# A change to a kernel

A Trainium2 kernel in Tile for eight cores. Each change is traced through the code before it is run; then its result is given, and at the end why.

## The inputs

From the reference program:

~~~python
D_MODEL = 1024
BATCH = 1
SEQ = 256
DEPTH = 1
GRID_W = 64
CTX_LEN = 256
EPS = 1e-6
RET_HEADS = 4
RET_QK_DIM = 256
RET_V_DIM = 512
RET_CHUNK = 128
ATTN_HEADS = 8
ATTN_KV_HEADS = 2
ATTN_HEAD_DIM = 128
Q_BLOCK = 128
ROPE_THETA = 10000.0
N_EXPERTS = 32
TOP_K = 4
EXPERT_FF = 1024
SWIGLU_LIMIT = 7.0
SWIGLU_ALPHA = 1.702
RET_QK_W = RET_HEADS * RET_QK_DIM
RET_V_W = RET_HEADS * RET_V_DIM
ATTN_Q_W = ATTN_HEADS * ATTN_HEAD_DIM
ATTN_KV_W = ATTN_KV_HEADS * ATTN_HEAD_DIM
IN_SIZES = (RET_QK_W, RET_QK_W, RET_V_W, RET_V_W, ATTN_Q_W, ATTN_KV_W, ATTN_KV_W, D_MODEL, D_MODEL)
IN_WIDTH = sum(IN_SIZES)
kernel_name = 'hybrid_retention_gqa_moe_diffusion_block'
_drawn_inputs = setup_float32
def setup_float32(seed: int = 0) -> dict:
    key = jax.random.key(0)
    ks = jax.random.split(key, 24)
    f32 = jnp.float32
    def nrm(k, shape, scale):
        return jax.random.normal(k, shape, f32) * scale
    base = -np.log1p(-2.0 ** (-5.0 - np.arange(RET_HEADS)))
    raw = jnp.asarray(np.log(np.expm1(base)).astype(np.float32))
    return {
        'x': nrm(ks[0], (BATCH, SEQ, D_MODEL), 1.0),
        'c': nrm(ks[1], (BATCH, D_MODEL), 1.0),
        'ctx': nrm(ks[2], (BATCH, CTX_LEN, D_MODEL), 1.0),
        'c_ctx': nrm(ks[3], (D_MODEL,), 1.0),
        'norm1': 1.0 + nrm(ks[4], (DEPTH, D_MODEL), 0.01),
        'norm2': 1.0 + nrm(ks[5], (DEPTH, D_MODEL), 0.01),
        'w_ada': nrm(ks[6], (DEPTH, D_MODEL, 6 * D_MODEL), 0.5 * D_MODEL ** -0.5),
        'b_ada': nrm(ks[7], (DEPTH, 6 * D_MODEL), 0.01),
        'w_in': nrm(ks[8], (DEPTH, D_MODEL, IN_WIDTH), D_MODEL ** -0.5),
        'ret_decay_f': raw + nrm(ks[9], (DEPTH, RET_HEADS), 0.05),
        'ret_decay_b': raw + nrm(ks[10], (DEPTH, RET_HEADS), 0.05),
        'attn_q_norm': 1.0 + nrm(ks[11], (DEPTH, ATTN_HEAD_DIM), 0.01),
        'attn_k_norm': 1.0 + nrm(ks[12], (DEPTH, ATTN_HEAD_DIM), 0.01),
        'w_ret_o': nrm(ks[13], (DEPTH, RET_V_W, D_MODEL), RET_V_W ** -0.5),
        'w_attn_o': nrm(ks[14], (DEPTH, ATTN_Q_W, D_MODEL), ATTN_Q_W ** -0.5),
        'w_out': nrm(ks[15], (DEPTH, D_MODEL, D_MODEL), D_MODEL ** -0.5),
        'w_router': nrm(ks[16], (DEPTH, D_MODEL, N_EXPERTS), D_MODEL ** -0.5),
        'b_router': nrm(ks[17], (DEPTH, N_EXPERTS), 0.01),
        'w_exp_in': nrm(ks[18], (DEPTH, N_EXPERTS, D_MODEL, 2 * EXPERT_FF), D_MODEL ** -0.5),
        'b_exp_in': nrm(ks[19], (DEPTH, N_EXPERTS, 2 * EXPERT_FF), 0.01),
        'w_exp_out': nrm(ks[20], (DEPTH, N_EXPERTS, EXPERT_FF, D_MODEL), EXPERT_FF ** -0.5),
        'b_exp_out': nrm(ks[21], (DEPTH, N_EXPERTS, D_MODEL), 0.01),
    }
def setup_float32(seed=0):
    import zlib
    import numpy as np
    out = dict(_drawn_inputs(seed))
    spreads = {}
    factors = {'norm1': 7.471,
     'norm2': 3.955,
     'b_ada': 3.001,
     'attn_q_norm': 8.0,
     'attn_k_norm': 8.0,
     'b_router': 21.897,
     'b_exp_in': 21.419,
     'b_exp_out': 64.0}
    for name, (base, spread) in spreads.items():
        noise = np.random.default_rng([zlib.crc32(name.encode()), seed]).standard_normal(out[name].shape)
        drawn = base * np.exp(spread * noise) if base else spread * noise
        out[name] = __import__('jax').numpy.asarray(drawn.astype(out[name].dtype))
    for name, factor in factors.items():
        out[name] = (out[name] * factor).astype(out[name].dtype)
    return out
def setup_inputs():
    return {k: jnp.asarray(v).astype(jnp.bfloat16) for k, v in setup_float32(0).items()}
~~~

## The kernel

This version passes the check below. Parts that the changes do not touch are left out, as marked.

~~~python
import math
import numpy as np
import ml_dtypes
import concourse.bass as bass
from concourse import mybir
BF = mybir.dt.bfloat16
F32 = mybir.dt.float32
AF = mybir.ActivationFunctionType
OP = mybir.AluOpType
AX = mybir.AxisListType
ET = mybir.EngineType
G8 = [list(range(8))]
EIGHT = ("core_a", "core_b", "hbm")
EPS = 1e-6
CAP = 64
def input_shard_spec():
    return {
# ... lines 18 to 24 stand in the diff
        "ret_decay_f": (None, ("core_a", "core_b")),
        "ret_decay_b": (None, ("core_a", "core_b")),
    }
def _consts():
    ident = np.eye(128)
    k = np.arange(128)
    p64 = np.zeros((128, 128)); p64[k, k ^ 64] = 1
    p32 = np.zeros((128, 128)); p32[k, k ^ 32] = 1
    upper = (k[:, None] < k[None, :]).astype(np.float64)
    f64 = 10000.0 ** (-np.arange(64) / 64.0)
    f32 = 10000.0 ** (-np.arange(32) / 32.0)
    fr = f64[k % 64]
    sg = np.where(k < 64, -1.0, 1.0)
    rows = np.arange(4); cols = np.arange(64)
    cR = np.cos(fr[:, None] * rows); sR = sg[:, None] * np.sin(fr[:, None] * rows)
    cC = np.cos(fr[:, None] * cols); sC = sg[:, None] * np.sin(fr[:, None] * cols)
    fa = f32[k % 32]
    sga = np.where((k % 64) < 32, -1.0, 1.0)
    iota = np.broadcast_to(np.arange(64)[None, :], (128, 64))
    b = np.concatenate([ident, p64, p32, upper, iota, cR, sR, cC, sC], axis=1)
    return b.astype(ml_dtypes.bfloat16)
def _rope_attn():
# ... lines 47 to 52 left out
    cr = np.where(top, np.cos(f * r), 1.0); cc = np.where(top, 1.0, np.cos(f * c))
    sr = np.where(top, sg * np.sin(f * r), sg); sc = np.where(top, 1.0, np.sin(f * c))
    return np.concatenate([cr, cc, sr, sc], axis=1).astype(np.float32)
C_ID, C_P64, C_P32, C_UP, C_IO = 0, 128, 256, 384, 512
C_CR, C_SR, C_CC, C_SC, C_END = 576, 580, 584, 648, 712
def kernel(tc, ins, outs):
    nc = tc.nc
    pe, act, dve, pool, sp = nc.tensor, nc.scalar, nc.vector, nc.gpsimd, nc.sync
    pid = nc.sync.partition_id()
    pidv = nc.vector.partition_id()
    consts = nc.inline_tensor(_consts(), name="kconst")
    rconst = nc.inline_tensor(_rope_attn(), name="rconst")
    x_d, ctx_d = ins["x"][0], ins["ctx"][0]
    wada, wi = ins["w_ada"][0], ins["w_in"][0]
    def evac_eng(i):
        return dve if i % 2 == 0 else act
    def copy(i, out, in_):
        if i % 2 == 0:
            dve.tensor_copy(out=out, in_=in_)
        else:
            act.copy(out=out, in_=in_)
    def affine(i, out, in_, scale, bias):
        if i % 2 == 0:
            dve.tensor_scalar(out=out, in0=in_, scalar1=scale, scalar2=bias, op0=OP.mult, op1=OP.add)
        else:
            act.activation(out=out, in_=in_, func=AF.Identity, scale=scale, bias=bias)
    def allgather(o, i, pat, stream):
        with tc.collective(replica_groups=G8, shared_outs=[o], sems=1, stream=stream) as cc:
            inc = cc.remote_dma_broadcast_einops(o, i, remote_sem=cc.sems[0], repeat=pat)
            cc.wait_inc(cc.sems[0], inc, acquire=[o])
    kp = tc.alloc_tile_pool(name="keep", bufs=1)
    wp = tc.alloc_tile_pool(name="wexp", bufs=1)
    lt = tc.alloc_tile_pool(name="late", bufs=1)
    ap_ = tc.alloc_tile_pool(name="attn", bufs=1, side="right")
    pp = tc.alloc_tile_pool(name="ps1", bufs=8, space=bass.MemoryType.PSUM)
    def ps(shape, dt=F32):
        return pp.tile(shape, dt, tag="p", name="p")
    def small(shape, name, dt=F32):
        return ap_.tile(shape, dt, name=name)
    def T(shape, name, tag, dt=F32, bufs=1):
        return ap_.tile(shape, dt, name=name, tag=tag, bufs=bufs)
    EU = [(e, u) for e in range(4) for u in range(3)]
    wt = {}
    def load_unit(e, u, pl, tag, ks=range(8), hold=False):
# ... lines 97 to 101 left out
        if (e, u) == (3, 2):
            for n in range(2):
                for k in range(0, 8, 2):
                    sp.dma_start(out=t[:, k * 1024:(k + 2) * 1024].rearrange("p (k f) -> p k f", k=2)[:, :, n * 512:(n + 1) * 512],
                                 in_=ins["w_exp_out"][0, e, k * 128:(k + 2) * 128, n * 512:(n + 1) * 512].rearrange(
                                     "(k p) f -> p k f", p=128))
            return
        for k in ks:
            if u < 2:
                src = ins["w_exp_in"][0, e, k * 128:(k + 1) * 128, :].rearrange("p (g h f) -> p g h f", g=2, h=2)[:, :, u, :]
                sp.dma_start(out=t[:, k * 1024:(k + 1) * 1024].rearrange("p (g f) -> p g f", g=2), in_=src)
            else:
                sp.dma_start(out=t[:, k * 1024:(k + 1) * 1024], in_=ins["w_exp_out"][0, e, k * 128:(k + 1) * 128, :])
# ... lines 115 to 123 left out
    act.add_instruction(mybir.InstLoadActFuncSet(name=nc.get_next_instruction_name(), act_func_set_id=6, engine=ET.Activation, ins=[], outs=[]))
# ... lines 125 to 128 left out
    cst = lt.tile([128, C_END], BF, name="cst")
    xs = ap_.tile([128, 4, 1024], BF, name="xs", tag="xs")
    n1 = ap_.tile([8, 128], BF, name="n1")
    sp.dma_start(out=cs[:, 0, :], in_=ins["c"][0, :].rearrange("(p k) -> p k", p=128))
    act.dma_start(out=cs[:, 1, :], in_=ins["c_ctx"][:].rearrange("(p k) -> p k", p=128))
    sp.dma_start(out=xs[:, 0:2, :], in_=ctx_d[:, :].rearrange("(t p) f -> p t f", p=128))
    sp.dma_start(out=dec[:, 0:1], in_=ins["ret_decay_f"][0, :].partition_broadcast(128))
    act.dma_start(out=dec[:, 1:2], in_=ins["ret_decay_b"][0, :].partition_broadcast(128))
    sp.dma_start(out=wa1[:], in_=wada[:, bass.ds(pid * 256, 256)].rearrange("(p k) f -> p k f", p=128))
    sp.dma_start(out=ba1[:], in_=ins["b_ada"][0, bass.ds(pid * 256, 256)].rearrange("(m p) -> p m", p=128))
    act.dma_start(out=cst[:], in_=consts[:, :])
    sp.dma_start(out=xs[:, 2:4, :], in_=x_d[:, :].rearrange("(t p) f -> p t f", p=128))
    sp.dma_start(out=n1[:], in_=ins["norm1"][0, :].rearrange("(k p) -> k p", p=128))
    wr = lt.tile([128, 8, 32], BF, name="wr")
    sp.dma_start(out=wr[:], in_=ins["w_router"][0].rearrange("(k p) f -> p k f", p=128))
    brb = lt.tile([128, 32], BF, name="brb")
# ... lines 145 to 152 stand in the diff
    act.dma_start(out=qkn[:, 1:2], in_=ins["attn_k_norm"][0, :].rearrange("(p o) -> p o", o=1))
    act.dma_start(out=rca[:], in_=rconst[:, :])
    ident = cst[:, C_ID:C_ID + 128]
    epst = kp.tile([128, 1], F32, name="epst")
    lsc = small([128, 1], "lsc")
    ones_b = lt.tile([128, 128], BF, name="ones_b")
    onesf2 = lt.tile([128, 128], F32, name="onesf2")
    ones_f = onesf2[0:1, :]
    idk = kp.tile([128, 128], BF, name="idk")
    identf = lt.tile([128, 128], F32, name="identf")
    p32f = ap_.tile([128, 128], F32, name="p32f")
    dve.memset(epst[:], EPS)
    dve.memset(lsc[:], math.log(1.0 / 16.0))
    dve.memset(ones_b[:], 1.0)
    wz = lt.tile([128, 512], BF, name="wz")
    dve.memset(wz[:], 0.0)
    def warm(n):
        o = ps([128, 512])
        for _ in range(n):
            pe.matmul(o[:], lhsT=wz[:, 0:128], rhs=wz[:], start=True, stop=True)
    warm(11)
    dve.memset(onesf2[:], 1.0)
# ... lines 175 to 178 left out
    for kt in range(2):
        df = T([128, 256], f"df{kt}", "df", F32, 2)
        db = T([128, 256], f"db{kt}", "db", F32, 2)
        dve.tensor_scalar(out=df[:], in0=io[:], scalar1=256.0 - kt * 128, scalar2=None, op0=OP.add)
        dve.tensor_scalar(out=db[:], in0=io[:], scalar1=-1.0, scalar2=256.0 + kt * 128, op0=OP.mult, op1=OP.add)
        dfb.append((df, db))
# ... lines 185 to 200 left out
    pm = ps([128, 2, 2, 2])
# ... lines 202 to 204 left out
    warm(13)
    m1 = small([128, 2, 2], "m1")
    m1h = small([128, 2, 2], "m1h")
    dve.tensor_tensor(out=m1h[:], in0=pm[:, :, 0, :], in1=ba1[:].unsqueeze(2).broadcast_to([128, 2, 2]), op=OP.add)
    dve.tensor_tensor(out=m1[:], in0=pm[:, :, 1, :], in1=m1h[:], op=OP.add)
    pool.tensor_copy(out=identf[:], in_=ident)
    pool.tensor_copy(out=idk[:], in_=ident)
    pool.tensor_copy(out=p32f[:], in_=cst[:, C_P32:C_P32 + 128])
    m1a = small([128, 8, 4], "m1a")
    allgather(m1a[:], m1[:].rearrange("p a b -> p (a b)"), "R p f -> S p R f", "mod1")
    wv = ap_.tile([128, 8, 384], BF, name="wv", tag="wv")
    dve.memset(wv[:, 0, 0:1], 0.0)
    for kt, (df, db) in enumerate(dfb):
        dve.tensor_tensor(out=D[:, kt, :], in0=df[:], in1=db[:], op=OP.add)
    def wload(name, off, w, tile_=None, c0=0):
        t = tile_ if tile_ is not None else ap_.tile([128, 8, w], BF, name=name, tag=name)
        sp.dma_start(out=t[:, :, c0:c0 + w], in_=wi[:, bass.ds(off, w)].rearrange("(k p) f -> p k f", p=128))
        return t
    head = pid // 2
    wload("wv", 2048 + pid * 256, 256, wv, 0)
    wload("wva", 7424 + (pid // 4) * 128, 128, wv, 256)
    wka = wload("wka", 7168 + (pid // 4) * 128, 128)
    wqa = wload("wqa", 6144 + pid * 128, 128)
    wk = wload("wk", 1024 + head * 256, 256)
    wq = wload("wq", head * 256, 256)
    wg = wload("wg", 4096 + pid * 256, 256)
    wgr = wload("wgr", 7680 + pid * 128, 128)
    wga = wload("wga", 8704 + pid * 128, 128)
    wro = lt.tile([128, 2, 1024], BF, name="wro", tag="wro")
    sp.dma_start(out=wro[:], in_=ins["w_ret_o"][0].rearrange("(p a) f -> p a f", a=2))
    wao = lt.tile([128, 1024], BF, name="wao", tag="wao")
    sp.dma_start(out=wao[:], in_=ins["w_attn_o"][0])
    wou = lt.tile([128, 8, 128], BF, name="wou")
    sp.dma_start(out=wou[:], in_=ins["w_out"][0].rearrange("(k p) f -> p k f", p=128))
# ... lines 239 to 263 left out
    def transposes(v):
        for k2 in range(4):
            pt = pts[v, k2] = ps([128, 2, 256])
# ... lines 267 to 273 left out
    n1T = ps([128, 8], BF)
# ... lines 275 to 277 left out
    dve.scalar_tensor_tensor(out=a1[:], in0=m1v[:, 8:16, :], scalar=1.0,
                             in1=n1T[:].unsqueeze(2).broadcast_to([128, 8, 2]), op0=OP.add, op1=OP.mult)
    hfs = {}
    def mod_f32(eng, v, k2):
        hf = hfs[v, k2] = T([128, 2, 256], "hf", ("hf0", "hf1", "hf2", "kan", "sg", "s2", "rn", "rn")[v * 4 + k2], F32, 1 + (v * 4 + k2 > 5))
        for kk in (k2 * 2, k2 * 2 + 1):
            src, sca, bia = pts[v, k2][:, kk % 2, :], a1[:, kk, 1 - v:2 - v], m1v[:, kk, 1 - v:2 - v]
            if eng is dve:
                dve.tensor_scalar(out=hf[:, kk % 2, :], in0=src, scalar1=sca, scalar2=bia, op0=OP.mult, op1=OP.add)
            else:
                act.activation(out=hf[:, kk % 2, :], in_=src, func=AF.Identity, scale=sca, bias=bia)
    def mod_hi(eng, v, k2):
        dst = hT[:, k2 * 2:k2 * 2 + 2, v * 256:v * 256 + 256]
        (eng.copy if eng is act else eng.tensor_copy)(out=dst, in_=hfs[v, k2][:])
# ... lines 292 to 314 left out
    for dst, c0 in ((cA, 0), (sA, 68)):
        pool.tensor_tensor(out=dst[:].rearrange("p (r c) -> p r c", r=4),
                           in0=rca[:, c0:c0 + 4].unsqueeze(2).broadcast_to([128, 4, 64]),
                           in1=rca[:, c0 + 4:c0 + 68].unsqueeze(1).broadcast_to([128, 4, 64]), op=OP.mult)
    xo = lt.tile([128, 2, 128], F32, name="xo")
    dve.tensor_copy(out=xo[:], in_=xs[:, 2:4, bass.ds(pidv * 128, 128)])
    wa2 = ap_.tile([128, 8, 512], BF, name="wa2", tag="xs")
    ba2 = ap_.tile([128, 4], BF, name="ba2")
    sp.dma_start(out=wa2[:], in_=wada[:, bass.ds(2048 + pid * 512, 512)].rearrange("(p k) f -> p k f", p=128))
    sp.dma_start(out=ba2[:], in_=ins["b_ada"][0, bass.ds(2048 + pid * 512, 512)].rearrange("(m p) -> p m", p=128))
# ... lines 325 to 330 left out
    def proj(w, m0, cols, step=1):
        o = ps([128, 256])[:]
# ... lines 333 to 335 left out
    def proj2(w, cols, o):
        for i, h in enumerate((hT, hL)):
# ... lines 338 to 340 left out
    def vproj(t, eng):
        o = ps([128, 384])
        for k in range(8):
            pe.matmul(o[:], lhsT=hT[:, k, t * 128:(t + 1) * 128], rhs=wv[:, k, :], start=k == 0, stop=k == 7)
        (eng.copy if eng is act else eng.tensor_copy)(out=v[:, t, :], in_=o[:])
# ... lines 346 to 353 left out
    def qknorm(s2, o, n, col, outt):
        pn = ps([128, n])
        pe.matmul(pn[:], lhsT=onesf2[:], rhs=s2[:], start=True, stop=True)
# ... lines 357 to 359 left out
    def rope_attn(src, dst):
        pr = ps([128, 256])
# ... lines 362 to 366 left out
        dve.tensor_tensor(out=dst, in0=t1[:], in1=t2[:], op=OP.add)
    kT = T([128, 2, 512], "kT", "kT", BF)
    qT = T([128, 2, 256], "qT", "qT", BF)
    def xproj(w, a):
        o = proj(w, a * 128, X)
        r = T([128, 256], "kr", "kr", BF, 4)
        act.copy(out=r[:], in_=o)
        return r
    def rope_ret(src, dst, a):
        pr = ps([128, 256])
# ... lines 377 to 379 left out
        if a == 0:
            c = cst[:, C_CR:C_CR + 4].unsqueeze(2).broadcast_to([128, 4, 64])
            s = cst[:, C_SR:C_SR + 4].unsqueeze(2).broadcast_to([128, 4, 64])
        else:
            c = cst[:, C_CC:C_CC + 64].unsqueeze(1).broadcast_to([128, 4, 64])
            s = cst[:, C_SC:C_SC + 64].unsqueeze(1).broadcast_to([128, 4, 64])
# ... lines 386 to 388 left out
        dve.tensor_tensor(out=dst, in0=t1[:], in1=t2[:], op=OP.add)
    vproj(0, dve)
    vproj(1, dve)
    for a in range(2):
        act.copy(out=kT[:, a, 0:256], in_=proj(wk, a * 128, C))
    ok = ps([128, 512])
# ... lines 395 to 397 left out
    for kt in range(2):
        df = T([128, 256], f"dg{kt}", "df", F32, 2)
        db = T([128, 256], f"dh{kt}", "db", F32, 2)
        dve.tensor_scalar(out=df[:], in0=io[:], scalar1=-128.0 * kt, scalar2=0.0, op0=OP.add, op1=OP.max)
        dve.tensor_scalar(out=db[:], in0=io[:], scalar1=-128.0 * kt, scalar2=0.0, op0=OP.add, op1=OP.min)
        dve.tensor_scalar(out=df[:], in0=df[:], scalar1=nlg[:, 0:1], scalar2=None, op0=OP.mult)
        dve.scalar_tensor_tensor(out=df[:], in0=db[:], scalar=lg[:, 1:2], in1=df[:], op0=OP.mult, op1=OP.add)
        act.activation(out=D[:, 2 + kt, :], in_=df[:], func=AF.Exp, bias=lsc[:])
    oq = ps([128, 256])
# ... lines 407 to 429 left out
    def ret_scores(kt):
        o = ps([128, 256])
# ... lines 432 to 434 left out
    def scores(qt):
        o = ps([128, 512])
# ... lines 437 to 451 left out
    def ptrans(qt, Pb):
        pt = ps([128, 4, 128], BF)
        for kt in range(4):
            pe.transpose(pt[:, kt, :], Pb[:, kt * 128:(kt + 1) * 128], ident)
        act.copy(out=PT[:, :, qt * 128:(qt + 1) * 128], in_=pt[:])
# ... lines 457 to 471 left out
    oT = ps([128, 2, 256])
# ... lines 473 to 478 left out
    pm2 = ps([128, 4, 2])
# ... lines 480 to 483 left out
    pq = ps([128, 2])
# ... lines 485 to 488 left out
    oa = ps([128, 256])
# ... lines 490 to 493 left out
    RA = [lt.tile([128, 8, 256], BF, name=f"RA{a}", tag=f"RA{a}") for a in range(2)]
    PR = lt.tile([128, 8, 2, 128], BF, name="PR", tag="RA2")
    PA = T([128, 8, 2, 128], "PA", "wk", BF)
    act.copy(out=pay[:, 2, :], in_=oa[:])
# ... lines 498 to 503 left out
    for t in range(2):
        for n in range(2):
            o = ps([128, 512])
            pe.matmul(o[:], lhsT=pay[:, 2, t * 128:(t + 1) * 128], rhs=wao[:, n * 512:(n + 1) * 512], start=True, stop=True)
            copy(n, part(PA, t, n), o[:].rearrange("p (s f) -> p s f", s=4))
    sqa = ap_.tile([128, 8, 2], F32, name="sqa", tag="hL")
    with tc.collective(replica_groups=G8, shared_outs=[sqa[:], RA[1][:]], sems=2, stream="sq") as cc:
        i0 = cc.remote_dma_broadcast_einops(sqa[:], sq1[:], remote_sem=cc.sems[0], repeat="R p f -> S p R f")
        i1 = cc.remote_dma_broadcast_einops(RA[1][:], PA[:].rearrange("p s t f -> p s (t f)"), remote_sem=cc.sems[1],
                                            rearrange="R p S f -> S p R f")
        cc.wait_inc(cc.sems[0], i0, acquire=[sqa[:]])
        cc.wait_inc(cc.sems[1], i1, acquire=[RA[1][:]])
    load_unit(*EU[3], wp, "u3", range(3, 5), hold=True)
    prs = {}
    for t in range(2):
        for n in range(2):
            o = prs[t, n] = ps([128, 512])
# ... lines 521 to 525 left out
    base = (pidv // 2) * 2
    dve.tensor_tensor(out=sqs[:].unsqueeze(1), in0=sqa[:, bass.ds(base, 1), :], in1=sqa[:, bass.ds(base + 1, 1), :], op=OP.add)
    m2 = small([128, 4], "m2")
    dve.tensor_tensor(out=m2[:], in0=pm2[:, :, 0], in1=ba2[:], op=OP.add)
    dve.tensor_tensor(out=m2[:], in0=m2[:], in1=pm2[:, :, 1], op=OP.add)
# ... lines 531 to 541 left out
    with tc.collective(replica_groups=G8, shared_outs=[m2a[:], RA[0][:]], sems=2, stream="ra") as cc:
        i0 = cc.remote_dma_broadcast_einops(m2a[:], m2[:], remote_sem=cc.sems[0], repeat="R p f -> S p R f")
        i1 = cc.remote_dma_broadcast_einops(RA[0][:], PR[:].rearrange("p s t f -> p s (t f)"), remote_sem=cc.sems[1],
                                            rearrange="R p S f -> S p R f")
        cc.wait_inc(cc.sems[0], i0, acquire=[m2a[:]])
        cc.wait_inc(cc.sems[1], i1, acquire=[RA[0][:]])
    pxo = ps([128, 2, 128])
    for t in range(2):
        pe.transpose(pxo[:, t, :], xo[:, t, :], identf[:])
    xoT = lt.tile([128, 256], F32, name="xoT")
    act.copy(out=xoT[:], in_=pxo[:].rearrange("p t f -> p (t f)"))
    n2T = ps([128, 8], BF)
    pe.transpose(n2T[:], n2[:], ident[0:8, 0:8])
    sgr = lt.tile([128, 256], F32, name="sgr", tag="sgr")
    sga = lt.tile([128, 256], F32, name="sga")
    for o, dst in zip(pgs, (sgr, sga)):
        sigmoid(dst[:], o)
    ap_.release()
    wp2 = tc.alloc_tile_pool(name="wexp2", bufs=1, side="right", reuse_waits="tile")
    kq = tc.alloc_tile_pool(name="keep2", bufs=1, side="right", reuse_waits="tile")
    b1 = kq.tile([128, 2048], BF, name="b1")
    sel = kq.tile([128, 4, CAP], BF, name="sel")
    pool.memset(b1[:], 0.0)
    pool.memset(sel[:], 0.0)
    for e in range(4):
        pool.memset(sel[32 * e:32 * e + 1, e, :], 1.0)
        sp.dma_start(out=b1[32 * e:32 * e + 1, :], in_=ins["b_exp_in"][0, e:e + 1, :])
    load_unit(*EU[4], wp2, "u4", range(0, 1))
    m2v = m2a[:].rearrange("p r m -> p (r m)")
# ... lines 571 to 586 stand in the diff
    dve.tensor_copy(out=wro_own[:], in_=wr[:, bass.ds(pidv, 1), :].rearrange("p o f -> p (o f)"))
    wrs = lt.tile([128, 32], F32, name="wrs")
    dve.tensor_scalar(out=wrs[:], in0=wro_own[:], scalar1=a2own[:], scalar2=None, op0=OP.mult)
    shb = lt.tile([128, 8, 128], BF, name="shb")
    pool.tensor_copy(out=shb[:], in_=sh2.unsqueeze(2).broadcast_to([128, 8, 128]))
    def gather_sum(src):
        o = ps([128, 256])
        for t in range(2):
            for i in range(8):
                pe.matmul(o[:, t * 128:(t + 1) * 128], lhsT=src[:, i, t * 128:(t + 1) * 128], rhs=idk[:], start=i == 0, stop=i == 7)
        return o
    pA = gather_sum(RA[1])
    warm(4)
    pR = gather_sum(RA[0])
    warm(3)
    y1 = lt.tile([128, 256], F32, name="y1", tag="y1")
    y2 = lt.tile([128, 256], F32, name="y2", tag="y2")
    dve.tensor_tensor(out=y2[:], in0=pA[:], in1=sga[:], op=OP.mult)
    dve.tensor_tensor(out=y1[:], in0=pR[:], in1=sgr[:], op=OP.mult)
    yb = lt.tile([128, 256], BF, name="yb")
    dve.tensor_tensor(out=yb[:], in0=y1[:], in1=y2[:], op=OP.add)
# ... lines 608 to 617 stand in the diff
    cvec = lt.tile([128, 32], F32, name="cvec")
    dve.tensor_tensor(out=cvec[:], in0=pc[:], in1=brb[:], op=OP.add)
    warm(6)
    pxT = ps([128, 256])
    for k in range(8):
        pe.matmul(pxT[:], lhsT=wou[:, k, :], rhs=yA[:, k, :], start=k == 0, stop=k == 7)
    x2T = lt.tile([128, 256], F32, name="x2T", tag="y1")
    sqT = lt.tile([128, 256], F32, name="sqT", tag="y2")
    dve.scalar_tensor_tensor(out=x2T[:], in0=pxT[:], scalar=gcs[0][:], in1=xoT[:], op0=OP.mult, op1=OP.add)
    act.activation(out=sqT[:], in_=x2T[:], func=AF.Square)
    px = ps([128, 2, 128])
    pl = ps([128, 2, 33])
    for t in range(2):
        for k in range(8):
            pe.matmul(px[:, t, :], lhsT=yA[:, k, t * 128:(t + 1) * 128], rhs=wou[:, k, :], start=k == 0, stop=k == 7)
        if t == 0:
            for t2 in range(2):
                pe.matmul(pl[:, t2, 0:32], lhsT=x2T[:, t2 * 128:(t2 + 1) * 128], rhs=wrs[:], start=True, stop=True)
            for t2 in range(2):
                pe.matmul(pl[:, t2, 32:33], lhsT=sqT[:, t2 * 128:(t2 + 1) * 128], rhs=onesf2[:, 0:1], start=True, stop=True)
    lp = lt.tile([128, 2, 33], F32, name="lp")
    dve.tensor_copy(out=lp[:], in_=pl[:])
    load_unit(*EU[4], wp2, "u4", range(6, 8), hold=True)
# ... lines 641 to 652 stand in the diff
        i0 = cc.remote_dma_broadcast_einops(lpA[:], lp[:].rearrange("p t f -> p (t f)"), remote_sem=cc.sems[0],
                                            repeat="R p f -> S p R f")
        i1 = cc.remote_dma_broadcast_einops(x2A[:], x2b[:].rearrange("p t f -> p (t f)"), remote_sem=cc.sems[1],
# ... lines 656 to 662 stand in the diff
    rsqrt(rs2[:], lsum[:, :, 32], 1.0 / 1024)
    x2n = kq.tile([128, 8, 2, 128], BF, name="x2n")
    x2Av = x2A[:].rearrange("p r (t f) -> p r t f", t=2)
    lgt = lt.tile([128, 2, 32], F32, name="lgt")
    mask = kq.tile([128, 2, 32], BF, name="mask")
    m8 = lt.tile([128, 2, 8], F32, name="m8")
    for t in range(2):
        dve.scalar_tensor_tensor(out=lgt[:, t, :], in0=lsum[:, t, 0:32], scalar=rs2[:, t:t + 1], in1=cvec[:], op0=OP.mult,
                                 op1=OP.add)
    for t in range(2):
        dve.max(out=m8[:, t, :], in_=lgt[:, t, :])
    mo = lt.tile([128, 2, 4], BF, name="mo")
    dve.tensor_tensor(out=mo[:], in0=lgt[:, :, bass.ds(pidv * 4, 4)], in1=m8[:, :, 3:4].broadcast_to([128, 2, 4]),
                      op=OP.is_ge)
    pp_ = ps([128, 2, 4])
    up = cst[:, C_UP:C_UP + 128]
# ... lines 679 to 682 left out
    dve.tensor_scalar(out=posn[:], in0=mo[:], scalar1=-4096.0, scalar2=4096.0, op0=OP.mult, op1=OP.add)
    warm(3)
# ... lines 685 to 688 left out
    dve.tensor_tensor(out=posn[:], in0=posn[:], in1=pp_[:], op=OP.add)
    act.activation(out=x2n[:, :, 0, :], in_=x2Av[:, :, 0, :], func=AF.Copy, scale=rs2[:, 0:1])
    S = lt.tile([128, 2, 4, CAP], BF, name="S")
    SW = kq.tile([128, 2, 4, 2, CAP], BF, name="SW")
    io64 = cst[:, C_IO:C_IO + CAP].unsqueeze(1).broadcast_to([128, 4, CAP])
    for t in range(2):
        dve.tensor_tensor(out=S[:, t], in0=io64, in1=posn[:, t].unsqueeze(2).broadcast_to([128, 4, CAP]), op=OP.is_equal)
    hG = kq.tile([128, 8, 4 * CAP], BF, name="hG")
    hgp = []
    for k in range(8):
        o = ps([128, 4 * CAP])
        for t in range(2):
            pe.matmul(o[:], lhsT=x2n[:, k, t, :], rhs=S[:, t, :, :].rearrange("p e c -> p (e c)"), start=t == 0, stop=t == 1)
        affine(k, hG[:, k, :], o[:], a2[:, k:k + 1], sh2[:, k:k + 1])
    dve.tensor_tensor(out=mask[:], in0=lgt[:], in1=m8[:, :, 3:4].broadcast_to([128, 2, 32]), op=OP.is_ge)
    for t in range(2):
        act.activation(out=e_[:, t, :], in_=lgt[:, t, :], func=AF.Exp, bias=nm[:, t, 0:1])
    for t in range(2):
        dve.scalar_tensor_tensor(out=e_[:, t, :], in0=e_[:, t, :], scalar=1.0, in1=mask[:, t, :], op0=OP.mult, op1=OP.mult,
                                 accum_out=nm[:, t, 1:2])
    dve.reciprocal(out=nm[:, :, 1], in_=nm[:, :, 1])
    comb = lt.tile([128, 2, 32], F32, name="comb")
    dve.tensor_tensor(out=comb[:], in0=e_[:], in1=nm[:, :, 1:2].broadcast_to([128, 2, 32]), op=OP.mult)
    co = lt.tile([128, 2, 4], F32, name="co")
    dve.tensor_scalar(out=co[:], in0=comb[:, :, bass.ds(pidv * 4, 4)], scalar1=0.5, scalar2=None, op0=OP.mult)
    for t in range(2):
        for h in range(2):
            dve.tensor_tensor(out=SW[:, t, :, h, :], in0=S[:, t], in1=co[:, t].unsqueeze(2).broadcast_to([128, 4, CAP]),
# ... lines 717 to 728 stand in the diff
    pool.memset(sel1[:], 1.0)
    pp.release()
    lt.release()
    mp = tc.alloc_tile_pool(name="moe", bufs=1, reuse_waits="tile")
    wp3 = tc.alloc_tile_pool(name="wexp3", bufs=1, reuse_waits="tile")
    for i in range(9, 11):
# ... lines 735 to 741 stand in the diff
            pe.matmul(spt[0][:], lhsT=idk[:], rhs=SWT[:, 0:2, :].rearrange("p e f -> p (e f)"), start=True, stop=True)
    def glu(pa, gt, sgm, ut, out):
        dve.tensor_scalar(out=gt[:], in0=pa[:, 0], scalar1=7.0, scalar2=None, op0=OP.min)
        act.activation(out=sgm[:], in_=gt[:], func=AF.Tanh, scale=1.702 / 2)
        dve.tensor_scalar(out=ut[:], in0=pa[:, 1], scalar1=7.0, scalar2=-7.0, op0=OP.min, op1=OP.max)
# ... lines 747 to 753 stand in the diff
        if u == 0:
            gls[e] = mp.tile([128, 8, CAP], BF, name="gl", tag="gl", bufs=2)
        w1 = wt[e, u][:].rearrange("p (k g f) -> p k g f", k=8, g=2)
        pa = pm_.tile([128, 2, 4, CAP], F32, name="pa", tag="pa", bufs=2)
        for g in range(2):
            for f in range(4):
                f0 = g * 1024 + (u * 4 + f) * 128
                pe.matmul(pa[:, g, f, :], lhsT=b1[:, f0:f0 + 128], rhs=sel[:, e, :], start=g + f == 0, stop=False)
        for k in range(8):
            for g in range(2):
                for f in range(4):
                    pe.matmul(pa[:, g, f, :], lhsT=w1[:, k, g, f * 128:(f + 1) * 128], rhs=hG[:, k, hs],
                              start=False, stop=k + g + f == 11)
            if k in spins:
                spin(1)
        gt = mp.tile([128, 4, CAP], F32, name="gt", tag="gt", bufs=2)
        sgm = mp.tile([128, 4, CAP], F32, name="sgm", tag="sgm", bufs=2)
        ut = mp.tile([128, 4, CAP], F32, name="ut", tag="ut", bufs=2)
        glu(pa, gt, sgm, ut, gls[e][:, u * 4:(u + 1) * 4, :])
# ... lines 773 to 778 left out
    def second(e):
        pos[e] = [pm_.tile([128, 512], F32, name=f"po{n}", tag=f"po{n}") for n in range(2)]
        oes[e] = mp.tile([128, 2, 512], BF, name="oe", tag="oe", bufs=2)
# ... lines 782 to 786 left out
        for n in range(2):
            copy(n, oes[e][:, n, :], pos[e][n][:])
    def scatter(e, n):
        for t in range(2):
            pe.matmul(pY[t][n][:], lhsT=SWT[:, e, t * 128:(t + 1) * 128], rhs=oes[e][:, n, :], start=e == 0, stop=e == 3)
# ... lines 792 to 795 left out
    pSW = pm_.tile([128, 4, 256], BF, name="pSW", tag="po0")
    for e in range(4):
        for t in range(2):
            pe.transpose(pSW[:, e, t * 128:(t + 1) * 128], SW[:, t, e].rearrange("p h c -> p (h c)"), idk[:])
    for h in range(2):
        copy(h + 1, SWT[:, 2 * h:2 * h + 2, :], pSW[:, 2 * h:2 * h + 2, :])
    pcT = pm_.tile([32, 256], BF, name="pcT", tag="po1")
    for t in range(2):
        pe.transpose(pcT[:, t * 128:(t + 1) * 128], cb[:, t, :], idk[:])
    combT = mp.tile([32, 256], BF, name="combT", tag="oe", bufs=2)
    act.copy(out=combT[:], in_=pcT[:])
    load_unit(3, 2, wp, "u0")
    first(1, 0)
    second(0)
    first(1, 1)
    for n in range(2):
# ... lines 812 to 824 stand in the diff
    first(2, 0)
    second(1)
    first(2, 1)
    for n in range(2):
        scatter(1, n)
    second(2)
    for n in range(2):
        scatter(2, n)
    spt.append(pm_.tile([128, 512], F32, name="spin", tag="po0"))
    first(3, 0, range(8))
    first(3, 1, range(3, 8))
    second(3)
    spt[0] = pm_.tile([128, 512], F32, name="spin2", tag="pa", bufs=2)
    gl, w2, po, oe = gls[3], w2v(3), pos[3], oes[3]
    for f in range(0, 8, 2):
        ffo(3, f, 0)
        spin(1)
    copy(0, oe[:, 0, :], po[0][:])
    pq_ = [po[1], pm_.tile([128, 512], F32, name="po2", tag="po0")]
    for f in range(0, 8, 2):
        for q in range(2):
            for h in range(2):
                c0 = 512 + q * 256
                pe.matmul(pq_[q][h * CAP:(h + 1) * CAP, 0:256], lhsT=gl[:, f + h, :], rhs=w2[:, f + h, c0:c0 + 256],
                          start=f == 0, stop=f == 6)
        if f == 6:
            spin(1)
        if f == 2:
            scatter(3, 0)
            for t in range(2):
                ysc(t, 0)
    for q in range(2):
        copy(q, oe[:, 1, q * 256:(q + 1) * 256], pq_[q][:, 0:256])
    for t in range(2):
        for q in range(2):
            pe.matmul(pY[t][1][:, q * 256:(q + 1) * 256], lhsT=SWT[:, 3, t * 128:(t + 1) * 128],
# ... lines 861 to 890 stand in the diff
        for e in range(4):
            ws = [wp.tile([128, 8192], BF, name=f"wo{e}{u}", tag=f"u{u + 1}") for u in range(3)]
            for u in range(2):
                for g in range(2):
                    c0 = g * 1024 + u * 512
                    sp.dma_start(out=ws[u][:].rearrange("p (k g f) -> p k g f", k=8, g=2)[:, :, g, :],
                                 in_=ins["w_exp_in"][0, e, :, c0:c0 + 512].rearrange("(k p) f -> p k f", p=128))
            sp.dma_start(out=ws[2][:].rearrange("p (k f) -> p k f", k=8),
                         in_=ins["w_exp_out"][0, e].rearrange("(k p) f -> p k f", p=128))
            w2 = ws[2][:].rearrange("p (k f) -> p k f", k=8)
            for t in range(2):
                hf = mp.tile([128, 8, 128], BF, name="hfo", tag="oe", bufs=2)
                for k0 in (0, 4):
                    o = pm_.tile([128, 4, 128], F32, name="ph", tag="pa", bufs=2)
                    for k in range(4):
                        pe.matmul(o[:, k, :], lhsT=x2n[:, k0 + k, t, :], rhs=idk[:], start=True, stop=True)
                    for k in range(4):
                        dve.tensor_scalar(out=hf[:, k0 + k, :], in0=o[:, k, :], scalar1=a2[:, k0 + k:k0 + k + 1],
                                          scalar2=sh2k[:, k0 + k:k0 + k + 1], op0=OP.mult, op1=OP.add)
                gl = mp.tile([128, 8, 128], BF, name="glo", tag="oe", bufs=2)
                for u in range(2):
                    w1 = ws[u][:].rearrange("p (k g f) -> p k g f", k=8, g=2)
                    for f0 in (0, 2):
                        pa = pm_.tile([128, 2, 2, 128], F32, name="pao", tag="pa", bufs=2)
                        for g in range(2):
                            for f in range(2):
                                c0 = (f0 + f) * 128
                                b0 = g * 1024 + u * 512 + c0
                                pe.matmul(pa[:, g, f, :], lhsT=b1[:, b0:b0 + 128],
                                          rhs=sel[:, e, :].unsqueeze(1).broadcast_to([128, 2, CAP]), start=True, stop=False)
                                for k in range(8):
                                    pe.matmul(pa[:, g, f, :], lhsT=w1[:, k, g, c0:c0 + 128], rhs=hf[:, k, :],
                                              start=False, stop=k == 7)
                        gt = mp.tile([128, 2, 128], F32, name="gto", tag="ut", bufs=2)
                        ut = mp.tile([128, 2, 128], F32, name="uto", tag="ut", bufs=2)
                        sgm = mp.tile([128, 2, 128], F32, name="sgmo", tag="sgm", bufs=2)
                        glu(pa, gt, sgm, ut, gl[:, u * 4 + f0:u * 4 + f0 + 2, :])
                for n in range(2):
                    o = pm_.tile([128, 512], F32, name="poo", tag="pa", bufs=2)
                    for f in range(8):
                        pe.matmul(o[:], lhsT=gl[:, f, :], rhs=w2[:, f, n * 512:(n + 1) * 512], start=f == 0, stop=f == 7)
                    oe = mp.tile([128, 512], BF, name="oeo", tag="gl", bufs=2)
                    dve.tensor_scalar(out=oe[:], in0=o[:], scalar1=wov[:, t, e:e + 1], scalar2=None, op0=OP.mult)
                    pe.matmul(pY[t][n][:], lhsT=idk[:], rhs=oe[:], start=e == 0, stop=e == 3)
# ... lines 935 to 959 stand in the diff
    wp.release()
    kp.release()
    kq.release()
    wp2.release()
~~~

## The check

Each version is built for the chip and then run in the instruction-level simulator with its race detector on. The run must end, and the outputs must be finite and agree with the reference within bounds. A version can fail by a data race, a semaphore race, a deadlock, NaN or inf, wrong values, a read of memory that it has not written, or a refusal by the build. The simulator fills memory that was never written with NaN and refuses most reads of bytes that still belong to an earlier tile. Tile gives a tile its slot at its first write; tiles of one tag take their slots in the order in which the code first writes them, while other ready work may be reordered; a deadlock over slots is found when the kernel is built.

## Change 1, to the kernel above

~~~diff
--- before.py
+++ after.py
@@ -18,7 +18,6 @@
         "w_exp_in": (None, EIGHT, None, None),
         "w_exp_out": (None, EIGHT, None, None),
         "b_exp_in": (None, EIGHT, None),
-        "b_exp_out": (None, None, EIGHT),
         "w_ret_o": (None, EIGHT, None),
         "w_attn_o": (None, EIGHT, None),
         "w_out": (None, None, EIGHT),
@@ -145,8 +144,8 @@
     sp.dma_start(out=brb[:], in_=ins["b_router"][0, :].partition_broadcast(128))
     n2 = lt.tile([8, 128], BF, name="n2")
     sp.dma_start(out=n2[:], in_=ins["norm2"][0, :].rearrange("(k p) -> k p", p=128))
-    b2 = kp.tile([32, 128], BF, name="b2")
-    sp.dma_start(out=b2[:], in_=ins["b_exp_out"][0])
+    b2 = kp.tile([32, 2, 64], BF, name="b2")
+    sp.dma_start(out=b2[:].unsqueeze(2), in_=ins["b_exp_out"][0].rearrange("e (n s j) -> e n s j", n=2, s=8)[:, :, bass.ds(pid, 1), :])
     qkn = ap_.tile([128, 2], BF, name="qkn")
     rca = ap_.tile([128, 136], F32, name="rca")
     act.dma_start(out=qkn[:, 0:1], in_=ins["attn_q_norm"][0, :].rearrange("(p o) -> p o", o=1))
@@ -571,16 +570,18 @@
     sh2 = m2v[:, 8:16]
     a2 = kp.tile([128, 8], F32, name="a2")
     dve.scalar_tensor_tensor(out=a2[:], in0=m2v[:, 16:24], scalar=1.0, in1=n2T[:], op0=OP.add, op1=OP.mult)
-    gb = kp.tile([128, 2, 128], F32, name="gb")
+    gb = kp.tile([128, 128], F32, name="gb")
+    gb2 = kp.tile([128, 2, 64], F32, name="gb2")
     gcs = []
-    dgs = []
-    for i, b0 in enumerate((0, 24)):
-        dgm = lt.tile([128, 128], F32, name=f"dg_{i}")
+    for i, b0 in enumerate((pidv, pidv // 2 + 24, pidv // 2 + 28)):
         gc = lt.tile([128, 1], F32, name=f"gc_{i}")
         gcs.append(gc)
-        dve.tensor_copy(out=gc[:], in_=m2v[:, bass.ds(pidv + b0, 1)])
-        dve.tensor_scalar(out=dgm[:], in0=identf[:], scalar1=gc[:], scalar2=None, op0=OP.mult)
-        dgs.append(dgm)
+        dve.tensor_copy(out=gc[:], in_=m2v[:, bass.ds(b0, 1)])
+    def gate_diag(i, tag):
+        d = lt.tile([128, 128], F32, name=f"dg_{i}", tag=tag)
+        dve.tensor_scalar(out=d[:], in0=identf[:], scalar1=gcs[i][:], scalar2=None, op0=OP.mult)
+        return d
+    dg0 = gate_diag(0, "dg_0")
     a2own = lt.tile([128, 1], F32, name="a2own")
     dve.tensor_copy(out=a2own[:], in_=a2[:, bass.ds(pidv, 1)])
     wro_own = lt.tile([128, 32], BF, name="wro_own")
@@ -608,10 +609,9 @@
     load_unit(*EU[4], wp2, "u4", range(1, 6), hold=True)
     yA = lt.tile([128, 8, 256], BF, name="yA")
     allgather(yA[:], yb[:], "R p f -> S p R f", "y")
-    for i, dgm in enumerate(dgs):
-        pg = ps([128, 128])
-        pe.matmul(pg[:], lhsT=onesf2[:], rhs=dgm[:], start=True, stop=True)
-        act.copy(out=gb[:, i, :], in_=pg[:])
+    pg = ps([128, 128])
+    pe.matmul(pg[:], lhsT=onesf2[:], rhs=dg0[:], start=True, stop=True)
+    act.copy(out=gb[:], in_=pg[:])
     pc = ps([128, 32])
     for k in range(8):
         pe.matmul(pc[:], lhsT=shb[:, k, :], rhs=wr[:, k, :], start=k == 0, stop=k == 7)
@@ -641,12 +641,10 @@
     load_unit(*EU[5], wp2, "u5")
     for i in range(6, 9):
         load_unit(*EU[i], wp2, f"u{i}")
-    x2 = kq.tile([128, 2, 128], F32, name="x2")
     x2b = lt.tile([128, 2, 128], BF, name="x2b")
     x2g = lt.tile([128, 2, 128], F32, name="x2g", tag="sgr")
-    dve.tensor_tensor(out=x2g[:], in0=px[:], in1=gb[:, 0:1, :].broadcast_to([128, 2, 128]), op=OP.mult)
+    dve.tensor_tensor(out=x2g[:], in0=px[:], in1=gb[:].unsqueeze(1).broadcast_to([128, 2, 128]), op=OP.mult)
     dve.tensor_tensor(out=x2b[:], in0=x2g[:], in1=xo[:], op=OP.add)
-    dve.tensor_tensor(out=x2[:], in0=x2g[:], in1=xo[:], op=OP.add)
     x2A = lt.tile([128, 8, 256], BF, name="x2A", tag="wro")
     lpA = lt.tile([128, 8, 66], F32, name="lpA", tag="wao")
     with tc.collective(replica_groups=G8, shared_outs=[x2A[:], lpA[:]], sems=2, stream="x2") as cc:
@@ -656,7 +654,11 @@
                                             repeat="R p f -> S p R f")
         cc.wait_inc(cc.sems[0], i0, acquire=[lpA[:]])
         cc.wait_inc(cc.sems[1], i1, acquire=[x2A[:]])
-    warm(13)
+    pg2 = ps([128, 2, 128])
+    for n in range(2):
+        pe.matmul(pg2[:, n, :], lhsT=onesf2[:], rhs=gate_diag(1 + n, f"RA{n}")[:], start=True, stop=True)
+    dve.tensor_copy(out=gb2[:].unsqueeze(2), in_=pg2[:].rearrange("p n (h j) -> p n h j", h=2)[:, :, bass.ds(pidv % 2, 1), :])
+    warm(11)
     lsum = lt.tile([128, 2, 33], F32, name="lsum")
     dve.reduce_sum(out=lsum[:].rearrange("p t f -> p (t f)"), in_=lpA[:].rearrange("p r f -> p f r"), axis=AX.X)
     rs2 = lt.tile([128, 2], F32, name="rs2")
@@ -717,12 +719,16 @@
                               op=OP.mult)
     wov = kq.tile([128, 2, 4], F32, name="wov")
     dve.scalar_tensor_tensor(out=wov[:], in0=posn[:], scalar=CAP - 0.5, in1=co[:], op0=OP.is_ge, op1=OP.mult)
+    x2 = kq.tile([128, 2, 2, 64], F32, name="x2")
+    x2h = x2A[:].rearrange("p (n q) (t h j) -> p n q t h j", n=2, t=2, h=2)
+    for n in range(2):
+        dve.tensor_copy(out=x2[:, :, n, :].unsqueeze(1).unsqueeze(3), in_=x2h[:, n, bass.ds(pidv // 2, 1), :, bass.ds(pidv % 2, 1), :])
     sh2k = kp.tile([128, 8], F32, name="sh2k")
     dve.tensor_copy(out=sh2k[:], in_=sh2)
     cb = kq.tile([128, 2, 32], BF, name="cb")
     dve.tensor_copy(out=cb[:], in_=comb[:])
     SWT = kq.tile([128, 4, 256], BF, name="SWT")
-    g2b = gb[:, 1:2, :].broadcast_to([128, 2, 128])
+    g2b = gb2[:].rearrange("p n j -> p (n j)").unsqueeze(1).broadcast_to([128, 2, 128])
     ms.__exit__(None, None, None)
     sel1 = kq.tile([128, 128], BF, name="sel1")
     cnti = kq.tile([128, 1], mybir.dt.int32, name="cnti")
@@ -735,7 +741,7 @@
         load_unit(*EU[i], wp3, f"u{i}")
     pm_ = tc.alloc_tile_pool(name="ps2", bufs=1, space=bass.MemoryType.PSUM)
     pY = [[pm_.tile([128, 512], F32, name=f"pY{t}{n}") for n in range(2)] for t in range(2)]
-    ys = [wp2.tile([128, 8, 128], BF, name=f"ys{t}", tag=("u6", "u7")[t]) for t in range(2)]
+    ys = [wp2.tile([128, 8, 2, 64], BF, name=f"ys{n}", tag=("u6", "u7")[n]) for n in range(2)]
     spt = []
     def spin(c):
         for _ in range(c):
@@ -747,7 +753,7 @@
         dve.scalar_tensor_tensor(out=ut[:], in0=ut[:], scalar=1.0, in1=gt[:], op0=OP.add, op1=OP.mult)
         dve.scalar_tensor_tensor(out=out, in0=sgm[:], scalar=1.0, in1=ut[:], op0=OP.add, op1=OP.mult)
     def ysc(t, n):
-        copy(t + n, ys[t][:, n * 4:(n + 1) * 4, :], pY[t][n][:].rearrange("p (s f) -> p s f", s=4))
+        copy(t + n, ys[n][:, :, t, :], pY[t][n][:].rearrange("p (s f) -> p s f", s=8))
     gls, oes, pos = {}, {}, {}
     def first(e, u, spins=()):
         hs = slice(e * CAP, (e + 1) * CAP)
@@ -812,13 +818,14 @@
         scatter(0, n)
     pb2 = pm_.tile([128, 2, 128], F32, name="pb2", tag="po1")
     for t in range(2):
-        pe.matmul(pb2[:, t, :], lhsT=combT[:, t * 128:(t + 1) * 128], rhs=b2[:], start=True, stop=True)
+        pe.matmul(pb2[:, t, :], lhsT=combT[:, t * 128:(t + 1) * 128], rhs=b2[:].rearrange("e n j -> e (n j)"), start=True, stop=True)
     pov = pm_.tile([128, 32], F32, name="pov", tag="po0")
     for t in range(2):
         pe.matmul(pov[:], lhsT=sel1[:], rhs=mask[:, t, :], start=t == 0, stop=t == 1)
     xb = mp.tile([128, 2, 128], F32, name="xb", tag="sgm", bufs=2)
     dve.tensor_tensor(out=xb[:], in0=pb2[:], in1=g2b, op=OP.mult)
-    dve.tensor_tensor(out=x2[:], in0=xb[:], in1=x2[:], op=OP.add)
+    x2f = x2[:].rearrange("p t n j -> p t (n j)")
+    dve.tensor_tensor(out=x2f, in0=xb[:], in1=x2f, op=OP.add)
     cnt = mp.tile([128, 1], F32, name="cnt", tag="ut", bufs=2)
     dve.reduce_max(out=cnt[:], in_=pov[:], axis=AX.X)
     dve.tensor_copy(out=cnti[:], in_=cnt[:])
@@ -861,30 +868,41 @@
                       rhs=oe[:, 1, q * 256:(q + 1) * 256], start=False, stop=q == 1)
     for t in range(2):
         ysc(t, 1)
-    spin(3)
-    yr = [wp2.tile([128, 8, 128], BF, name=f"yr{t}", tag=("u4", "u5")[t]) for t in range(2)]
-    fb = mp.tile([128, 2, 128], BF, name="fb", tag="gl", bufs=2)
-    with tc.collective(replica_groups=G8, shared_outs=[r[:] for r in yr], sems=2, stream="fin") as cc:
-        inc = [cc.remote_dma_broadcast_einops(yr[t][:], ys[t][:], remote_sem=cc.sems[t], rearrange="R p S f -> S p R f")
-               for t in range(2)]
-        for t in range(2):
-            cc.wait_inc(cc.sems[t], inc[t], acquire=[yr[t][:]])
+    spin(1)
+    yr = [wp2.tile([128, 8, 128], BF, name=f"yr{n}", tag=("u4", "u5")[n]) for n in range(2)]
+    fb = mp.tile([128, 2, 2, 64], BF, name="fb", tag="gl", bufs=2)
+    fA = [[wp3.tile([128, 8, 64], BF, name=f"fA{n}{t}", tag=("u9", "u10")[t] if n == 0 else f"fB{t}") for t in range(2)]
+          for n in range(2)]
     fos = [None, None]
-    fA = [wp3.tile([128, 8, 128], BF, name=f"fA{t}", tag=("u9", "u10")[t]) for t in range(2)]
-    for t in range(2):
-        pf = pm_.tile([128, 128], F32, name="pf", tag="pa", bufs=2)
+    def exchange(stream):
+        with tc.collective(replica_groups=G8, shared_outs=[r[:] for r in yr], sems=2, stream=stream) as cc:
+            inc = [cc.remote_dma_broadcast_einops(yr[n][:], ys[n][:].rearrange("p s t f -> p s (t f)"), remote_sem=cc.sems[n],
+                                                  rearrange="R p S f -> S p R f") for n in range(2)]
+            for n in range(2):
+                cc.wait_inc(cc.sems[n], inc[n], acquire=[yr[n][:]])
+    def own_sum(n):
+        pf = pm_.tile([128, 2, 64], F32, name="pf", tag="pa", bufs=2)
         for r in range(8):
-            pe.matmul(pf[:], lhsT=idk[:], rhs=yr[t][:, r, :], start=r == 0, stop=r == 7)
-        fo = fos[t] = mp.tile([128, 128], F32, name=f"fo{t}", tag="gt", bufs=2)
-        dve.tensor_tensor(out=fo[:], in0=pf[:], in1=gb[:, 1, :], op=OP.mult)
-        dve.tensor_tensor(out=fb[:, t, :], in0=fo[:], in1=x2[:, t, :], op=OP.add)
-    with tc.collective(replica_groups=G8, shared_outs=[r[:] for r in fA], sems=2, stream="out") as cc:
-        inc = [cc.remote_dma_broadcast_einops(fA[t][:], fb[:, t, :], remote_sem=cc.sems[t], repeat="R p f -> S p R f")
-               for t in range(2)]
-        for t in range(2):
-            cc.wait_inc(cc.sems[t], inc[t], acquire=[fA[t][:]])
-    for t in range(2):
-        (sp if t == 0 else act).dma_start(out=outs[0][0, t * 128:(t + 1) * 128, :], in_=fA[t][:].rearrange("p r f -> p (r f)"))
+            pe.matmul(pf[:].rearrange("p t j -> p (t j)"), lhsT=idk[:], rhs=yr[n][:, r, :], start=r == 0, stop=r == 7)
+        return pf, gb2[:, n:n + 1, :].broadcast_to([128, 2, 64])
+    def gather(stream):
+        with tc.collective(replica_groups=G8, shared_outs=[r[:] for h in fA for r in h], sems=4, stream=stream) as cc:
+            inc = [cc.remote_dma_broadcast_einops(fA[n][t][:], fb[:, n, t, :], remote_sem=cc.sems[2 * n + t],
+                                                  repeat="R p f -> S p R f") for n in range(2) for t in range(2)]
+            for n in range(2):
+                for t in range(2):
+                    cc.wait_inc(cc.sems[2 * n + t], inc[2 * n + t], acquire=[fA[n][t][:]])
+        for n in range(2):
+            for t in range(2):
+                (sp if t == 0 else act).dma_start(out=outs[0][0, t * 128:(t + 1) * 128, n * 512:(n + 1) * 512],
+                                                  in_=fA[n][t][:].rearrange("p r f -> p (r f)"))
+    exchange("fin")
+    for n in range(2):
+        pf, g = own_sum(n)
+        fo = fos[n] = mp.tile([128, 2, 64], F32, name=f"fo{n}", tag="gt", bufs=2)
+        dve.tensor_tensor(out=fo[:], in0=pf[:], in1=g, op=OP.mult)
+        dve.tensor_tensor(out=fb[:, n], in0=fo[:], in1=x2[:, :, n, :], op=OP.add)
+    gather("out")
     ms.__exit__(None, None, None)
     longest = nc.values_load(cnti[0:1, 0:1], min_val=0, max_val=256, skip_runtime_bounds_check_because="a count of tokens")
     with tc.If(longest > CAP, preferred_fallthrough_block=False):
@@ -935,25 +953,14 @@
         for t in range(2):
             for n in range(2):
                 ysc(t, n)
-        with tc.collective(replica_groups=G8, shared_outs=[r[:] for r in yr], sems=1, stream="fin2") as cc:
-            inc = sum(cc.remote_dma_broadcast_einops(yr[t][:], ys[t][:], remote_sem=cc.sems[0], rearrange="R p S f -> S p R f")
-                      for t in range(2))
-            cc.wait_inc(cc.sems[0], inc, acquire=[r[:] for r in yr])
-        fb2 = mp.tile([128, 2, 128], BF, name="fb2", tag="gl", bufs=2)
-        for t in range(2):
-            pf = pm_.tile([128, 128], F32, name="pf2", tag="pa", bufs=2)
-            for r in range(8):
-                pe.matmul(pf[:], lhsT=idk[:], rhs=yr[t][:, r, :], start=r == 0, stop=r == 7)
-            f2 = mp.tile([128, 128], F32, name="f2", tag="ut", bufs=2)
-            dve.tensor_tensor(out=f2[:], in0=pf[:], in1=gb[:, 1, :], op=OP.mult)
-            dve.tensor_tensor(out=f2[:], in0=f2[:], in1=fos[t][:], op=OP.add)
-            dve.tensor_tensor(out=fb2[:, t, :], in0=f2[:], in1=x2[:, t, :], op=OP.add)
-        with tc.collective(replica_groups=G8, shared_outs=[r[:] for r in fA], sems=1, stream="out2") as cc:
-            inc = sum(cc.remote_dma_broadcast_einops(fA[t][:], fb2[:, t, :], remote_sem=cc.sems[0], repeat="R p f -> S p R f")
-                      for t in range(2))
-            cc.wait_inc(cc.sems[0], inc, acquire=[r[:] for r in fA])
-        for t in range(2):
-            sp.dma_start(out=outs[0][0, t * 128:(t + 1) * 128, :], in_=fA[t][:].rearrange("p r f -> p (r f)"))
+        exchange("fin2")
+        for n in range(2):
+            pf, g = own_sum(n)
+            f2 = mp.tile([128, 2, 64], F32, name="f2", tag="ut", bufs=2)
+            dve.tensor_tensor(out=f2[:], in0=pf[:], in1=g, op=OP.mult)
+            dve.tensor_tensor(out=f2[:], in0=f2[:], in1=fos[n][:], op=OP.add)
+            dve.tensor_tensor(out=fb[:, n], in0=f2[:], in1=x2[:, :, n, :], op=OP.add)
+        gather("out2")
     pm_.release()
     wp3.release()
     mp.release()
~~~

### Trace

1. The hunks, in order.
 - Shard spec: the `b_exp_out` entry goes.
 - `b2` becomes [32,2,64], loaded with an index on `pid`.
 - Gates: `gb` becomes [128,128], `gb2` [128,2,64] is new in `kp`, there are three `gc` tiles, and `gate_diag` makes `lt` tiles under a given tag.
 - The loop over two `pg` becomes one `pg`.
 - The early f32 `x2` write is removed, and `gb[:].unsqueeze(1)` is used.
 - `pg2` and `gb2` come after the "x2" collective, with diagonals in tags RA0 and RA1; `warm(13)` becomes `warm(11)`.
 - `x2` [128,2,2,64] in `kq` is copied from `x2A`; `g2b` comes from `gb2`.
 - `ys` is per n, [128,8,2,64], tags u6/u7; `ysc` changes to match.
 - `b2`, as rhs of the `pb2` matmuls, and `x2f` become views in (n j) order.
 - Ending: `exchange`, `own_sum`, `gather`; `fA` becomes four tiles, tags u9, u10 and the new fB0, fB1 in `wp3`; the gather has four semaphores.
 - Overflow branch: the same helpers, with `fb` reused in place of `fb2`.

2. Shard spec and `b2`. The DMA's input `"e (n s j) -> e n s j"` needs 1024 columns: n=2, s=8, j=64. With the entry gone the array should be whole, as `b_ada` is read whole and indexed by `pid`. `ds(pid,1)` gives [32,2,1,64], and `b2[:].unsqueeze(2)` is [32,2,1,64]. The issuer is `sp` and `pid` is the sync engine's value. Shapes close.

3. Gate columns. `m2v` has 32 columns of 128 channels: gate 1 at 0..7, shift at 8..15, scale at 16..23, gate 2 at 24..31. New ownership is column n*512 + pid*64 + j. Its chunk is n*4 + pid//2 and its half pid%2. For pid=0, n=0: chunk 24, half 0. For pid=5, n=0: column 320, chunk 26, half 1; `pidv // 2 + 24` = 26. For pid=7, n=1: column 960, chunk 31, half 1; 3+28 = 31. These agree.

4. Can `gate_diag(1 + n, f"RA{n}")` overwrite RA while it is read? RA0 and RA1 are 4096 B a partition and the diagonal 512 B. `gather_sum(RA[1])` and `gather_sum(RA[0])` are written earlier, and the new tile gets its slot only after those reads. All remote arrivals were waited for by `cc.wait_inc(..., acquire=[RA[1][:]])` and its twin. Sources `identf` and `gcs` were written earlier and live in `lt`, which is released later. Closed.

5. `pg2` is 1024 B in one bank. The n=1 matmul's `start=True` clears written bits over the bank, but n=0 was already complete, and the Trainium skill's PSUM page states that bits are cleared, not data. The DVE copy has one PSUM input, shapes [128,2,1,64] on both sides. The eight-slot tag "p" is clear: among the printed users between `pR` and `pg2`, each is either only written (the `warm` tiles) or drained by an operation that does not depend on `pg2`. Closed.

6. `x2`. `x2A[p, r, t*128+f]` holds channel r*128+f. `x2h` splits r into (n q) and f into (h j). For pid=5, n=1: q=2, r=6, h=1, channel 832; ownership gives 512+320 = 832. The destination `x2[:, :, n, :].unsqueeze(1).unsqueeze(3)` is [128,1,2,1,64], the same as the source. Two of four free dims have size 1, so the address needs only two steps. `x2A` is bf16 where the old `x2` was f32; this is one more bf16 rounding of a value that leaves as bf16. The copies stand before `lt.release()`. Closed.

7. Views. `pb2` columns follow (n j), `g2b` is (n j), and `x2f` is [128,2,128] in the order t, (n j). They match.

8. Final exchange. `ysc(t,n)` splits `pY[t][n]` into 8×64 and writes `ys[n][:, :, t, :]`, [128,8,64]. Block S is sent to core S as (t f), so `yr[n][:, r, :]` is 128 wide, and `own_sum` sums r=0..7 into [128,2,64]. `fb[:, n]` is [128,2,64], and `fb[:, n, t, :]` goes to `fA[n][t][:, r, :]`. The output slice is n*512 + r*64. First case n=t=0 uses sems[0]; last case n=t=1 uses sems[3]; each wait has its own semaphore. Values and waits close.

9. `fb` across the branch. It holds one of two "gl" slots and is now written again after the `oeo` loop, so it stays live through it. Can `oeo` starve? Each `oeo` is written by DVE, read by one matmul, then done. With slots taken from a free pool, the other slot serves all sixteen in turn. `fos` keeps both "gt" slots, but `gto` uses tag "ut". No cycle follows, unless slots rotate strictly, which the printed lines do not show.

10. Space: fB0 and fB1 are new tags. Each is 8*64*2 = 1024 B, so `wp3` grows by 2048 B. The other resizes cancel: `gb`+`gb2` is 1024 as `gb` was, `x2` is 1024 both times, `b2` is 256 both times. Late pools coexist: `kp`, `wp`, `mp`, `wp3` on one side, `wp2`, `kq` on the other.
 - Expert slots: u0..u3 in `wp`, u4..u8 in `wp2`, u9 and u10 in `wp3`. That is 11 × 16384 = 180224 B, taking each as the 8192 bf16 elements that `wo` and the views need.
 - `kp` printed, padded to 32: epst 32, idk 256, b2 256, a2 32, gb 512, gb2 512, sh2k 32 = 1632.
 - `kq`: b1 4096, sel 512, x2n 4096, mask 128, SW 2048, hG 4096, wov 32, x2 1024, cb 128, SWT 2048, sel1 256, cnti 32 = 18496.
 - `mp`: gl 2×1024, oe 2×2048, gt, sgm and ut 2×1024 each = 12288.
 - Before: 180224+1632+18496+12288 = 212640. After: 214688.

11. The limit. The Trainium skill's SBUF page gives 224 KiB active less 16 KiB for DMA descriptors, about 208 KiB = 212992 B. The earlier version fits with 352 B spare, so unseen `kp` tiles can be at most tiny. The new one is over by 1696 B. Could a resize elsewhere give it back? `dg_1` left `lt`, but `lt` is already released when `wp3` is placed. The replaced `fA` tiles and `fb2` shared existing tags, so they free nothing. Could fB fall inside another slot? Its tag is its own, so it has its own slot. Keeping eleven units resident and reloading u0 for the twelfth also fits a limit near this figure: a twelfth would have made 229024 B. The doubt is only whether the reserve really is 16 KiB here.

12. Weighing. Indices, waits, banks and slot lifetimes agree with the new column ownership. The fault that follows from the printed sizes is the 2048 B of fB0 and fB1 against 352 B of room, certain on every schedule and met at the build. Second, much weaker, is `fb` kept in "gl" through the overflow loop. The forecast is a refusal for space; should the usable size be larger, the version would be expected to pass.

Verdict before the run: the build refuses it (chance of passing: 40 in 100).

### Result

The version was refused by the build.

~~~text
ValueError: Not enough space for pool "wexp3" with 34 kb per partition, max_allocated=0 in MemoryType.SB. There was 32.1875 kb per partition left
Pool allocated at kernel.py:856
~~~

## Trying a fix

Steps 10 and 11 found this. "wexp3" asks 34 kb: u9 and u10 are 32, `fB0` and `fB1` 2. Only 32.1875 kb was left, so 1856 B are short. Both tiles need dead slots: "u8" after `second(2)`, `hG` after `first(3, 1)`; the branch uses neither.

~~~diff
--- before.py
+++ after.py
@@ -696,5 +696,5 @@
     for t in range(2):
         dve.tensor_tensor(out=S[:, t], in0=io64, in1=posn[:, t].unsqueeze(2).broadcast_to([128, 4, CAP]), op=OP.is_equal)
-    hG = kq.tile([128, 8, 4 * CAP], BF, name="hG")
+    hG = kq.tile([128, 8, 4 * CAP], BF, name="hG", tag="hG")
     hgp = []
     for k in range(8):
@@ -872,6 +872,6 @@
     yr = [wp2.tile([128, 8, 128], BF, name=f"yr{n}", tag=("u4", "u5")[n]) for n in range(2)]
     fb = mp.tile([128, 2, 2, 64], BF, name="fb", tag="gl", bufs=2)
-    fA = [[wp3.tile([128, 8, 64], BF, name=f"fA{n}{t}", tag=("u9", "u10")[t] if n == 0 else f"fB{t}") for t in range(2)]
-          for n in range(2)]
+    fA = [[wp3.tile([128, 8, 64], BF, name=f"fA0{t}", tag=("u9", "u10")[t]) for t in range(2)],
+          [wp2.tile([128, 8, 64], BF, name="fA10", tag="u8"), kq.tile([128, 8, 64], BF, name="fA11", tag="hG")]]
     fos = [None, None]
     def exchange(stream):
~~~

"wexp3" falls to 32 kb against 32.1875 left, and no other pool grows, since 1024 B fits in the 16384 B of "u8" and the 4096 B of `hG`. Both slots are free before the gather, and nothing in the overflow branch claims them. The remaining risk is a fault that the space refusal hid: `fb` staying in "gl" through the branch, or the doubly indexed copy of `x2A`. Both look sound, so a pass is likelier than not. Chance of passing: 77 in 100.

The patched version passed the check.

The pass confirms that the build places `wexp3` at 32 kb and that the second fault feared in the forecast did not show; the patched version was not run on a chip. The patch cures the fault for the check and gives up nothing of the change. That "u8" is dead "after `second(2)`" rests partly on left-out lines. `SWT` shows another place: 2048 B in `kq`, last read before the exchange. The explicit tag on `hG` was not tested alone.

## Why change 1 failed

Tiles of one tag share slots sized to the largest of them, and a new tag has slots of its own; that rule comes from the tool, the limit from the message. Before the change both `fA` tiles took the tags u9 and u10, whose slots the expert weights had already sized, so the output gather added nothing to the pool.

On a chip. The build refuses this version, so no program exists and nothing reaches a chip.

The trace in hindsight. Steps 10 and 11 decided it: the two new tags add 2048 B to `wp3`, with almost nothing to spare. False in step 11: "fits with 352 B spare" and "over by 1696 B"; by the message the room beyond the two units was 0.1875 kb = 192 B, and the excess 1856 B. Step 12 repeats the false figure in "against 352 B of room". The sum of 212640 B counted the printed tiles; with the 192 B of room it gives about 212,800 B usable, 160 B less than the 212992 B taken. The message does not state the reserve itself. The second suspicion, `fb` held in "gl" through the overflow loop, stands in the patched version too, which passed.

To carry over. When a change splits a tile and gives the pieces new tags in a pool placed into nearly full memory, add up the pool per tag in bytes: a piece under an existing tag with a slot at least as large costs nothing, a new tag costs its whole slot size, once for each of its `bufs`.
